# A change to a kernel

A Trainium2 kernel in Tile. Each change is traced through the code before it is run; then its result is given, and at the end why.

## The inputs

From the reference program:

~~~python
D_MODEL = 1024
BATCH = 1
SEQ = 256
DEPTH = 1
HEAD_DIM = 64
RWKV_HEADS = 8
RWKV_WIDTH = RWKV_HEADS * HEAD_DIM
MOBA_HEADS = 8
MOBA_WIDTH = MOBA_HEADS * HEAD_DIM
DECAY_LORA = 64
AAA_LORA = 64
GATE_LORA = 160
MOBA_BLOCK = 256
MOBA_TOPK = 3
Q_CHUNK = 64
ROT_DIM = HEAD_DIM // 4
ROPE_THETA = 500000.0
D_FF = 2816
CONV_WIDTH = 3
NORM_EPS = 1e-6
GN_EPS = 64e-5
N_BRANCH = 2
RWKV_IN = 3 * RWKV_WIDTH + DECAY_LORA + AAA_LORA + GATE_LORA
MOBA_IN = 3 * MOBA_WIDTH
GATE_IN = N_BRANCH * D_MODEL
IN_COLS = RWKV_IN + MOBA_IN + GATE_IN
kernel_name = 'hybrid_rwkv7_moba_convffn_block'
_drawn_inputs = setup_inputs
def setup_inputs(seed: int = 0) -> dict:
    key = jax.random.key(seed)
    ks = iter(jax.random.split(key, 32))
    L = DEPTH
    f32 = jnp.float32
    def nrm(shape, scale):
        return jax.random.normal(next(ks), shape, f32) * scale
    def unif(shape, lo, hi):
        return jax.random.uniform(next(ks), shape, f32, lo, hi)
    x = nrm((BATCH, SEQ, D_MODEL), 1.0)
    positions = jnp.broadcast_to(jnp.arange(SEQ, dtype=jnp.int32), (BATCH, SEQ))
    return {
        'x': x,
        'positions': positions,
        'norm1_g': 1.0 + nrm((L, D_MODEL), 0.02),
        'w_in': nrm((L, D_MODEL, IN_COLS), D_MODEL ** -0.5),
        'rwkv_mu': unif((L, RWKV_IN), 0.0, 1.0),
        'w_decay_up': nrm((L, DECAY_LORA, RWKV_WIDTH), 0.5 * DECAY_LORA ** -0.5),
        'decay_bias': unif((L, RWKV_WIDTH), -6.5, -1.5),
        'w_aaa_up': nrm((L, AAA_LORA, RWKV_WIDTH), 0.5 * AAA_LORA ** -0.5),
        'aaa_bias': nrm((L, RWKV_WIDTH), 0.1),
        'w_gate_up': nrm((L, GATE_LORA, RWKV_WIDTH), GATE_LORA ** -0.5),
        'rwkv_k_k': 0.85 + nrm((L, RWKV_WIDTH), 0.05),
        'rwkv_k_a': 1.0 + nrm((L, RWKV_WIDTH), 0.05),
        'rwkv_r_k': nrm((L, RWKV_HEADS, HEAD_DIM), 0.1),
        'rwkv_ln_g': 1.0 + nrm((L, RWKV_WIDTH), 0.02),
        'rwkv_ln_b': nrm((L, RWKV_WIDTH), 0.02),
        'q_norm_g': 1.0 + nrm((L, HEAD_DIM), 0.02),
        'k_norm_g': 1.0 + nrm((L, HEAD_DIM), 0.02),
        'w_branch_a': nrm((L, RWKV_WIDTH, D_MODEL), RWKV_WIDTH ** -0.5),
        'w_branch_b': nrm((L, MOBA_WIDTH, D_MODEL), MOBA_WIDTH ** -0.5),
        'w_out': nrm((L, D_MODEL, D_MODEL), D_MODEL ** -0.5),
        'norm2_g': 1.0 + nrm((L, D_MODEL), 0.02),
        'w_ffn_up': nrm((L, D_MODEL, 2 * D_FF), D_MODEL ** -0.5),
        'ffn_conv_w': nrm((L, CONV_WIDTH, D_FF), CONV_WIDTH ** -0.5),
        'ffn_conv_b': nrm((L, D_FF), 0.02),
        'w_ffn_down': nrm((L, D_FF, D_MODEL), D_FF ** -0.5),
    }
def setup_inputs(seed=0):
    import zlib
    import numpy as np
    out = dict(_drawn_inputs(seed))
    spreads = {}
    factors = {'norm1_g': 3.945,
     'w_decay_up': 8.0,
     'aaa_bias': 4.131,
     'rwkv_k_k': 30.566,
     'rwkv_k_a': 2.938,
     'rwkv_ln_g': 60.685,
     'rwkv_ln_b': 57.073,
     'q_norm_g': 29.251,
     'k_norm_g': 28.695,
     'norm2_g': 11.317,
     'ffn_conv_b': 16.134}
    for name, (base, spread) in spreads.items():
        noise = np.random.default_rng([zlib.crc32(name.encode()), seed]).standard_normal(out[name].shape)
        drawn = base * np.exp(spread * noise) if base else spread * noise
        out[name] = jnp.asarray(drawn.astype(out[name].dtype))
    for name, factor in factors.items():
        out[name] = (out[name] * factor).astype(out[name].dtype)
    return out
~~~

## The kernel

This version passes the check below. Parts that the changes do not touch are left out, as marked.

~~~python
import math
from contextlib import ExitStack
import numpy as np
import concourse.bass as bass
import concourse.tile as tile
from concourse import mybir
F32 = mybir.dt.float32
F32R = mybir.dt.float32r
I32 = mybir.dt.int32
AF = mybir.ActivationFunctionType
OP = mybir.AluOpType
AX = mybir.AxisListType
PSUM = bass.MemoryType.PSUM
DRAM = bass.MemoryType.DRAM
S = 256
D = 1024
H = 8
N = 64
CW = 512
DFF = 2816
RWKV_IN = 1824
MOBA0 = RWKV_IN
GATE0 = RWKV_IN + 3 * CW
ROT = 16
HALF = 8
NORM_EPS = 1e-6
GN_EPS = 64e-5
SLACK = {"chain": 1.7, "att": 1.4, "lv1": 2.5, "gn": 2.0}
DEC = math.exp(-0.5)
NEG = -3.0e38
def body(tc, x, positions, norm1_g, w_in, rwkv_mu, w_decay_up, decay_bias, w_aaa_up,
         aaa_bias, w_gate_up, k_k, k_a, r_k, ln_g, ln_b, q_norm_g, k_norm_g, w_branch_a,
         w_branch_b, w_out, norm2_g, w_up, conv_w, conv_b, w_down, out):
    nc = tc.nc
    act, dve, pool, pe = nc.scalar, nc.vector, nc.gpsimd, nc.tensor
    ctx = ExitStack()
    with ctx:
        cst = ctx.enter_context(tc.tile_pool(name="cst", bufs=1))
        wp = ctx.enter_context(tc.tile_pool(name="wp", bufs=1))
        sb = ctx.enter_context(tc.tile_pool(name="sb", bufs=1))
        ps = ctx.enter_context(tc.tile_pool(name="ps", bufs=1, space=PSUM))
        dr = ctx.enter_context(tc.tile_pool(name="dr", bufs=1, space=DRAM))
        joined = [False]
        NB4, NRAW, NHI, NLO = 10, 4, 4, 3
        def b8(name, shape):
            return sb.tile(shape, F32, name=name, tag="b8", bufs=5)
        def b4(name, shape=(128, 4, 256), dt=F32):
            return sb.tile(list(shape), dt, name=name, tag="b4", bufs=NB4)
        def by(name, shape=(128, 4, 256), dt=F32):
            return cst.tile(list(shape), dt, name=name, tag="by", bufs=4)
        def t1(name, shape=(128, 256), dt=F32):
            return sb.tile(list(shape), dt, name=name, tag="c1", bufs=8)
        def b2(name, shape, dt=F32):
            return sb.tile(shape, dt, name=name, tag="b2", bufs=9)
        def acc(name="acc"):
            return ps.tile([128, 512], F32, name=name, tag="acc", bufs=3)
        def chp(name="ch"):
            return ps.tile([128, 512], F32, name=name, tag="ch", bufs=3)
        def atp(name="at"):
            return ps.tile([128, 512], F32, name=name, tag="at", bufs=2)
        xr = x.rearrange("b s d -> (b s) d")
        def load_x():
            xs = []
            for t in range(2):
                xt = b4("x").rearrange("p a b -> p (a b)")
                for cs in (slice(0, 512), slice(512, 1024)):
                    nc.sync.dma_start(xt[:, cs], xr[t * 128:(t + 1) * 128, cs])
                xs.append(xt)
            return xs
        def rows(ap, n):
            return ap.rearrange("o d -> (o d)").rearrange("(n c) -> n c", c=128)
        p0 = t1("p0", (8, 128))
        p1 = t1("p1", (51, 128))
        p2 = t1("p2", (88, 128))
        mu1 = rwkv_mu[0]
        rk1 = r_k[0].rearrange("h n -> (h n)").rearrange("(n c) -> n c", c=128)
        x_sb = load_x()
        AR = b8("AR", [128, 16, 2, 64])
        ones = cst.tile([128, 512], mybir.dt.bfloat16, name="ones")
        idle = acc("idle")
        def keep_warm(n):
            for _ in range(n):
                pe.matmul(idle, ones[:, 0:128], ones, start=True, stop=True)
        jp = t1("jp", (128, 128), I32)
        jl = t1("jl", (128, 2, 64), I32)
        ident = cst.tile([128, 128], F32, name="ident")
        eps1 = cst.tile([128, 2], F32, name="eps1")
        warm = cst.tile([128, 1], F32, name="warm")
        gmask = cst.tile([128, 128], F32, name="gmask")
        bones = cst.tile([128, 128], F32, name="bones")
        rowf = cst.tile([128, 1], F32, name="rowf")
        cmask = cst.tile([128, 128], F32, name="cmask")
        rst = cst.tile([128, 4 * S], mybir.dt.bfloat16, name="rst")
        def late_consts():
            pool.memset(rst, 1.0)
            pool.memset(rst.rearrange("p (c i) -> p c i", i=64)[:, :, 0:1], 0.0)
            pool.memset(wgu[0:96, 1], 0.0)
            pool.memset(bones, 0.0)
            for q in range(2):
                pool.memset(bones[64 * q:64 * q + 64, 64 * q:64 * q + 64], 1.0)
            pool.tensor_scalar(gmask[:, 0:64], jl[:, 0], 0.0, None, op0=OP.is_gt)
            pool.tensor_scalar(gmask[:, 64:128], jl[:, 1], 0.0, None, op0=OP.is_ge)
            pool.tensor_scalar(cmask, jp, 0.0, NEG, op0=OP.is_gt, op1=OP.mult)
        def masks():
            dve.tensor_reduce(rowf, ident.rearrange("p (a b c) -> p a b c", a=4, b=2)[:, :, 1, :],
                              axis=AX.XY, op=OP.add)
        par = cst.tile([128, 59], F32, name="par")
        cpar = cst.tile([128, 88], F32, name="cpar")
        G1, MU, DB, AB, KK_, KA, RK, LG, LB, G2 = 0, 8, 23, 27, 31, 35, 39, 43, 47, 51
        omm = cst.tile([128, 15], F32, name="omm")
        omka = cst.tile([128, 4], F32, name="omka")
        def late_params():
            pt = atp("pt")
            pe.transpose(pt[:, 0:51], p1, ident[:51, :51])
            pe.transpose(pt[:, 64:152], p2, ident[:88, :88])
            dve.tensor_copy(par[:, 8:59], pt[:, 0:51])
            dve.tensor_copy(cpar, pt[:, 64:152])
            dve.tensor_scalar(omm, par[:, MU:MU + 15], -1.0, 1.0, op0=OP.mult, op1=OP.add)
            dve.tensor_scalar(omka, par[:, KA:KA + 4], -1.0, 1.0, op0=OP.mult, op1=OP.add)
        def col(i):
            return par[:, i:i + 1]
        wdu = cst.tile([128, CW], F32, name="wdu")
        wgu = cst.tile([128, 2, CW], F32, name="wgu")
        gqk = cst.tile([128, 2, 64], F32, name="gqk")
        posi = sb.tile([128, 2], I32, name="posi")
        loads, at_ = [], 0
        for r, n in ((mu1[0:1792].rearrange("(n c) -> n c", c=128), 14),
                     (mu1[1696:1824].rearrange("(n c) -> n c", c=128), 1),
                     (rows(decay_bias, 4), 4), (rows(aaa_bias, 4), 4), (rows(k_k, 4), 4), (rows(k_a, 4), 4),
                     (rk1, 4), (rows(ln_g, 4), 4), (rows(ln_b, 4), 4), (rows(norm2_g, 8), 8)):
            loads.append((p1[at_:at_ + n], r))
            at_ += n
        loads += [(p2[0:66], conv_w[0].rearrange("w (n c) -> (w n) c", c=128)), (p2[66:88], rows(conv_b, 22)),
                  (wdu[0:64], w_decay_up[0]), (wdu[64:128], w_aaa_up[0]),
                  (wgu[:, 0], w_gate_up[0, 0:128]), (wgu[96:128, 1], w_gate_up[0, 128:160])]
        for i, g in enumerate((q_norm_g, k_norm_g)):
            loads.append((gqk[:, i], bass.AP(tensor=g.tensor, offset=g.offset, ap=[[0, 128], [1, 64]])))
        loads.append((posi, positions[0].rearrange("(t p) -> p t", p=128)))
        def small_loads(n):
            for _ in range(n):
                nc.gpsimd.dma_start(*loads.pop(0))
        last_exp, last_tanh = [], []
        trig = cst.tile([128, 2, 2, HALF], F32, name="trig")
        def rope_tables():
            ang = sb.tile([128, 2, 2, HALF], F32, name="ang")
            posf = sb.tile([128, 2], F32, name="posf")
            dve.tensor_copy(posf, posi)
            inv = sb.tile([128, HALF], F32, name="inv")
# ... lines 149 to 153 left out
            turns = sb.tile([128, 2, 2, HALF], F32, name="turns")
            MAGIC = 12582912.0
            dve.tensor_scalar(turns[:, 0], ang[:, 0], 1.0 / (2 * math.pi), None, op0=OP.mult)
            dve.tensor_scalar(turns[:, 1], turns[:, 0], 0.25, None, op0=OP.add)
            dve.tensor_scalar(turns, turns, MAGIC, None, op0=OP.add)
            dve.tensor_scalar(turns, turns, MAGIC, None, op0=OP.subtract)
            c1 = 6.28125
            c2 = float(np.float32(round((2 * math.pi - c1) * 2 ** 20) / 2 ** 20))
# ... lines 162 to 165 left out
            dve.tensor_scalar(ang[:, 1], ang[:, 1], math.pi / 2, None, op0=OP.add)
            dve.tensor_scalar(ang, ang, 3.1415925, -3.1415925, op0=OP.min, op1=OP.max)
            with tc.issue_after(last_exp[0]):
                act.activation(trig, ang, AF.Sin)
        queue, raws, halves, ready = [], [], [], []
        def load_next(first=False):
            if queue:
                ap = queue.pop(0)
                k, c = ap.shape[1], ap.shape[2]
                raw = wp.tile([128, 1024], F32, name="raw", tag="raw", bufs=NRAW)
                rv = raw[:, :k * c].rearrange("p (k c) -> p k c", k=k)
                for ks in ((slice(0, 2), slice(2, 4)) if first else (slice(0, k),)):
                    nc.sync.dma_start(rv[:, ks], ap[:, ks])
                raws.append((raw, k, c))
        nhi = [0]
        def split_hi():
            if raws:
                nhi[0] += 1
                eng = dve if nhi[0] in (4, 5, 6) else act
                raw, k, c = raws.pop(0)
                hi = wp.tile([128, 1024], F32R, name="whi", tag="whi", bufs=NHI)
                if eng is act:
                    act.copy(hi[:, :k * c], raw[:, :k * c])
                else:
                    eng.tensor_copy(hi[:, :k * c], raw[:, :k * c])
                halves.append((raw, hi, k, c))
        def split_lo(eng=dve):
            if halves:
                raw, hi, k, c = halves.pop(0)
                n = k * c
                lo = wp.tile([128, 1024], F32R, name="wlo", tag="wlo", bufs=NLO)
                eng.tensor_tensor(lo[:, :n], raw[:, :n], hi[:, :n].bitcast(F32), op=OP.subtract)
                ready.append((hi[:, :n].rearrange("p (k c) -> p k c", k=k),
                              lo[:, :n].rearrange("p (k c) -> p k c", k=k)))
                load_next()
        def weights(n=1):
            w = ready.pop(0)
            for _ in range(n):
                split_lo()
                split_hi()
            return w
        win = w_in[0].rearrange("(k p) c -> p k c", p=128)
        def run(gen):
            for _ in gen:
                pass
        def wst(o, n, xh, xl):
            nk, k0 = xh.shape[1], 0
            while k0 < nk:
                wh, wl = weights()
                kb = wh.shape[1]
                for m in range(n):
                    om, ms = o[:, m * 256:m * 256 + 256], slice(m * 128, m * 128 + 128)
                    for k in range(kb):
                        pe.matmul(om, wh[:, k, ms], xh[:, k0 + k], start=k0 + k + m == 0, stop=False,
                                  skip_group_check=True)
                        pe.matmul(om, wh[:, k, ms], xl[:, k0 + k], start=False, stop=False,
                                  skip_group_check=True)
                    for k in range(kb):
                        pe.matmul(om, wl[:, k, ms], xh[:, k0 + k], start=False,
                                  stop=k0 + k == nk - 1 and m == n - 1, skip_group_check=True)
                    yield 0.33 * kb, 0
                k0 += kb
        def xst(ps_, xh, xl, ahead=False):
            nk, k0 = xh.shape[1], 0
            kb = 1024 // ps_[0].shape[1]
            while k0 < nk:
                wh, wl = weights({nk - 2 * kb: 2, nk - kb: 0}.get(k0, 1) if ahead else 1)
                kb = wh.shape[1]
                for t in range(2):
                    ts = slice(t * 128, t * 128 + 128)
                    for k in range(kb):
                        K = k0 + k
                        pe.matmul(ps_[t], xh[:, K, ts], wh[:, k], start=K == 0, stop=False)
                        pe.matmul(ps_[t], xl[:, K, ts], wh[:, k], start=False, stop=False)
                    for k in range(kb):
                        K = k0 + k
                        pe.matmul(ps_[t], xh[:, K, ts], wl[:, k], start=False, stop=K == nk - 1)
                    yield 0.65 * kb, 0
                k0 += kb
# ... lines 245 to 248 left out
        def kh(ap, c0, n):
            kb = 1024 // n
            return [ap[:, k:k + kb, c0:c0 + n] for k in range(0, ap.shape[1], kb)]
        queue += kh(win, 1536, 256) + kh(win, 1696, 128)
        for c, n in ((512, 256), (768, 256), (0, 256), (256, 256), (MOBA0, CW), (1024, 256), (1280, 256),
                     (MOBA0 + CW, CW), (GATE0 + D, 256), (MOBA0 + 2 * CW, CW), (GATE0 + D + 256, 256),
                     (GATE0 + D + 512, 256), (GATE0 + D + 768, 256)):
            queue += kh(win, c, n)
        for j in range(4):
            queue += kh(win, GATE0 + 256 * j, 256)
        for br in (1, 0):
            for j in range(4):
                queue += kh(wb[br], 256 * j, 256)
        WCUT = (0, 512, 1024)
        for c0, c1 in zip(WCUT, WCUT[1:]):
            queue += kh(wo, c0, c1 - c0)
        for j in range(11):
            queue += kh(wu, 256 * j, 256) + kh(wu, DFF + 256 * j, 256)
            if j:
                queue += [wd[:, 2 * j - 2:2 * j - 1, :], wd[:, 2 * j - 1:2 * j, :]]
        queue += [wd[:, 20:21, :], wd[:, 21:22, :]]
        hx = cst.tile([128, 8, 2, S], F32R, name="hx", tag="hx")
        hh, hl = hx[:, :, 0], hx[:, :, 1]
        def first_steps():
            for i in range(NRAW):
                load_next(i == 0)
            dve.memset(ones, 1.0)
            dve.memset(eps1[:, 0:1], NORM_EPS)
            dve.memset(eps1[:, 1:2], GN_EPS)
            keep_warm(8)
            nc.scalar.dma_start(p0, rows(norm1_g, 8))
            pool.iota(jp, pattern=[[1, 128]], base=0, channel_multiplier=-1)
            pool.tensor_scalar(ident, jp, 0.0, None, op0=OP.is_equal)
            for q in range(2):
                pool.iota(jl[64 * q:64 * q + 64], pattern=[[0, 2], [1, 64]], base=0, channel_multiplier=-1)
            small_loads(11)
            act.activation(warm, eps1[:, 0:1], AF.Sqrt)
            ss = sb.tile([128, 2, 2], F32, name="ss1")
            rs = sb.tile([128, 2], F32, name="rs1")
            pts = [(chp if j < 3 else atp)("xt").rearrange("p (k t c) -> p k t c", k=2, t=2) for j in range(4)]
            def at(k):
                return pts[k // 4 * 2 + k % 2][:, k % 4 // 2]
            for t in range(2):
                xn = [b2("xn1", [128, 512]) for _ in range(2)]
                for hf in range(2):
                    act.activation(xn[hf], x_sb[t][:, hf * 512:hf * 512 + 512], AF.Square,
                                   accum_out=ss[:, t, hf:hf + 1])
                    if hf == 0:
                        dve.tensor_scalar(ss[:, t, 0:1], ss[:, t, 0:1], 1.0 / D, NORM_EPS,
                                          op0=OP.mult, op1=OP.add)
                act.activation(rs[:, t:t + 1], ss[:, t, 1:2], AF.Sqrt, scale=1.0 / D, bias=ss[:, t, 0:1])
                dve.reciprocal(rs[:, t:t + 1], rs[:, t:t + 1])
                for hf in range(2):
                    src = x_sb[t][:, hf * 512:hf * 512 + 512]
                    if t and hf:
                        act.activation(xn[hf], src, AF.Copy, scale=rs[:, t:t + 1])
                    else:
                        dve.tensor_scalar(xn[hf], src, rs[:, t:t + 1], None, op0=OP.mult)
                if t == 0:
                    pt = atp("pt")
                    pe.transpose(pt[:, 0:8], p0, ident[:8, :8])
                    keep_warm(2)
                    dve.tensor_copy(par[:, 0:8], pt[:, 0:8])
                for k in (0, 2, 1, 3, 4, 6, 5, 7):
                    pe.transpose(at(k)[:, t], xn[k // 4][:, k % 4 * 128:k % 4 * 128 + 128], ident)
                if t == 0:
                    keep_warm(2)
            def high(k):
                act.activation(hh[:, k], at(k).rearrange("p t c -> p (t c)"), AF.Copy, scale=col(G1 + k))
            def low(k):
                dve.scalar_tensor_tensor(hl[:, k], at(k).rearrange("p t c -> p (t c)"), col(G1 + k),
                                         hh[:, k].bitcast(F32), op0=OP.mult, op1=OP.subtract)
            raw, k, c = raws.pop(0)
            hi = wp.tile([128, 1024], F32R, name="whi", tag="whi", bufs=NHI)
            halves.append((raw, hi, k, c))
            for k in range(6):
                high(k)
            for k in range(2):
                dve.tensor_copy(hi[:, k * 512:k * 512 + 512], raw[:, k * 512:k * 512 + 512])
                low(k)
            split_lo(pool)
            small_loads(len(loads))
            split_hi()
            high(6)
            high(7)
            for k in range(2, 8):
                low(k)
            split_lo()
            split_hi()
            p = acc()
            for b in range(2):
                w, wl = ready.pop(0)
                for k in range(4):
                    K = 4 * b + k
                    for i, xx in enumerate((hh, hl)):
                        for m in range(2):
                            pe.matmul(p[:, m * 256:m * 256 + 256], w[:, k, m * 128:m * 128 + 128], xx[:, K],
                                      start=K + i + m == 0, stop=False, skip_group_check=True)
                for k in range(4):
                    for m in range(2):
                        pe.matmul(p[:, m * 256:m * 256 + 256], wl[:, k, m * 128:m * 128 + 128],
                                  hh[:, 4 * b + k], start=False, stop=b == 1 and k == 3 and m == 1,
                                  skip_group_check=True)
            late_params()
            split_lo()
            split_hi()
            act.activation(warm, eps1[:, 0:1], AF.Sigmoid)
            late_consts()
            return p
        E = mybir.EngineType
        with tc.manual_schedule(engines={E.PE, E.Activation, E.DVE, E.Pool}):
            p = first_steps()
        def shift(dst, p, i):
            act.activation(dst, p, AF.Copy, scale=omm[:, i:i + 1])
            dve.scalar_tensor_tensor(dst[:, 1:S], p[:, 0:S - 1], col(MU + i), dst[:, 1:S],
                                     op0=OP.mult, op1=OP.add)
        def proj2():
            p = acc()
            yield from wst(p, 2, hh, hl)
            return p
        def now(gen):
            while True:
                try:
                    next(gen)
                except StopIteration as e:
                    return e.value
        xwa = t1("xwa")
        xg = b2("xg", [128, 2, S])
        shift(xwa, p[:, 0:256], 12)
        act.activation(xwa[0:64], xwa[0:64], AF.Tanh)
        shift(xg[:, 0], p[:, 256:512], 13)
        p = acc()
        run(wst(p, 1, hh, hl))
        shift(xg[:, 1], p[:, 0:256], 14)
        def flat(t):
            return t.rearrange("p a b -> p (a b)")
        def ch16(t):
            return t.rearrange("p a (c i) -> p (a c) i", i=64)
        def ch4(t):
            return t.rearrange("p a (c i) -> p a c i", i=64)
        def bsl(q):
            return slice(64 * (1 - q), 64 * (1 - q) + 64)
        def half(q):
            return slice(64 * q, 64 * q + 64)
        zs = {}
        done = {}
        yah = []
        PAR = ((0, half(0)), (1, half(1)))
        QA = ((0, 0), (1, 1), (0, 1), (1, 0))
        def gslot(ct, c=0):
            return 8 * (ct % 2) + 4 * (ct // 2) + c
        def proj4(nm, i0):
            z = b4("z" + nm)
            for j in range(2):
                p = yield from proj2()
                for i in range(2):
                    shift(z[:, 2 * j + i], p[:, i * 256:(i + 1) * 256], i0 + 2 * j + i)
            zs[nm] = z
        def need(nm, d):
            while nm not in d:
                yield 0, 0.5
        def chain():
            sg, av, kp = b4("sg"), b4("av"), b4("kp")
            pw = [[(chp if j else atp)() for _ in range(2)] for j in range(2)]
            for ct in range(4):
                for n, lo_ in enumerate((0, 64)):
                    pe.matmul(pw[ct // 2][n][:, ct % 2 * 256:ct % 2 * 256 + 256],
                              wdu[lo_:lo_ + 64, ct * 128:(ct + 1) * 128],
                              xwa[lo_:lo_ + 64], start=True, stop=True)
            for ct in range(4):
# ... lines 419 to 424 left out
            L = by("L")
# ... lines 426 to 432 left out
            PC = cst.tile([128, 4, 4], F32, name="PC")
# ... lines 434 to 469 left out
            KB = cst.tile([128, 2112], F32, name="KB", tag="KB")
            def kbv(q, a):
                return KB[:, 64 * q:64 * q + 2048].rearrange("p (u a i) -> p u a i", a=2, i=64)[:, :, a]
            def kb(q, u):
                return KB[half(q), 128 * u + 64 * q:128 * u + 64 * q + 128]
# ... lines 475 to 489 left out
            G = [b8(f"G{q}", [128, 16, 128]) for q in range(2)]
            d1 = dr.tile([128, 256], F32, name="d1")
            d2 = dr.tile([8, 2, 16, 256], F32, name="d2")
            Tb = sb.tile([128, 16, 16], F32, name="Tb")
            def banks(nm):
                return [[(chp if j else atp)(nm) for _ in range(2)] for j in range(2)]
# ... lines 496 to 530 left out
            tmp = sb.tile([128, 64], F32, name="tmp")
# ... lines 532 to 541 left out
            X = b4("X", (128, 16, 64))
# ... lines 543 to 558 left out
            VU = b8("VU", [128, 4, 2, 4, 64])
# ... lines 560 to 604 left out
            def quad(side, h):
                return slice(64 * side + 32 * h, 64 * side + 32 * h + 32)
            def two_banks(nm, n):
                return [chp(nm)[:, 0:8 * n].rearrange("p (u n) -> p u n", n=n) for _ in range(2)]
# ... lines 609 to 616 left out
            P = b2("P", [128, 2, 8, 32])
# ... lines 618 to 649 left out
            P = b2("P", [128, 2, 8, 32])
# ... lines 651 to 665 left out
            def group_norm():
                for c in range(4):
# ... lines 668 to 670 left out
                    st = sb.tile([128, 3, 4], F32, name="st", tag="st", bufs=2)
# ... lines 672 to 701 left out
                def two(nm):
                    return [chp(nm).rearrange("p (a n) -> p a n", a=8) for _ in range(2)]
# ... lines 704 to 755 left out
        def finish_qk(p, i, t):
# ... lines 757 to 762 left out
            r2 = sb.tile([128, 8], F32, name="r2", tag="r2", bufs=2)
# ... lines 764 to 769 left out
            ro = sb.tile([128, 4, 8, HALF], F32, name="ro", tag="ro", bufs=2)
# ... lines 771 to 779 left out
        def flat3(t):
            return t.rearrange("p h n -> p (h n)")
        def attention():
# ... lines 783 to 797 left out
            sc1 = cst.tile([128, 2112], F32, name="sc1", tag="KB")[:, 0:2048].rearrange("p (h k) -> p h k", k=256)
# ... lines 799 to 812 left out
            def softmax(t, j, nh, sc):
                nk = 128 * (t + 1)
                mx = sb.tile([128, nh], F32, name="mx", tag="mx", bufs=2)
                dve.tensor_reduce(mx, sc, axis=AX.X, op=OP.max)
                dve.tensor_scalar(mx, mx, -0.125, None, op0=OP.mult)
                sm = sb.tile([128, nh], F32, name="sm", tag="sm", bufs=2)
                for h in range(nh):
                    act.activation(sc[:, h], sc[:, h], AF.Exp, scale=0.125, bias=mx[:, h:h + 1],
                                   accum_out=sm[:, h:h + 1])
                dve.reciprocal(sm, sm)
                dve.tensor_tensor(sc, sc, sm[:, :, None].to_broadcast([128, nh, nk]), op=OP.mult)
            def turned_w(t, j, nh, sc):
                pTs = []
                for g in range(2):
                    pp = atp("ppt")
                    pT = b2("pT", [128, 512])
                    for i in range(4):
                        h, b = g * nh // 2 + i // (t + 1), i % (t + 1)
                        pe.transpose(pp[:, i * 128:i * 128 + 128], sc[:, h, b * 128:b * 128 + 128], ident)
                    act.copy(pT, pp)
                    pTs.append(pT)
                return pTs
            def weighted(t, pTs):
                po = atp("po").rearrange("p (i c) -> p i c", i=4)
                for ct in range(4):
                    for b in range(t + 1):
                        for q, hs in PAR:
                            n = (2 * ct + q) * (t + 1) + b
                            pe.matmul(po[hs, ct], qkv[2][:, b, 2 * ct + q],
                                      pTs[n // 4][:, n % 4 * 128:n % 4 * 128 + 128],
                                      start=ct + b == 0, stop=ct == 3 and b == t, skip_group_check=True)
                hv = ybh[:, :, t * 128:t * 128 + 128]
                act.copy(hv, po)
                dve.tensor_tensor(ybl[:, :, t * 128:t * 128 + 128], po, hv.bitcast(F32), op=OP.subtract)
# ... lines 847 to 864 left out
        def gates(br, j):
            if j % 2 == 0:
                gt2 = b4("gt", (128, 2, 512))
                gts[br][j:j + 2] = gt2[:, 0], gt2[:, 1]
            p = yield from proj2()
            last_tanh[:] = [act.activation(gts[br][j], p, AF.Tanh, scale=0.5).ins]
        mhl = []
        def branch(br, yh, yl):
            for j in range(4):
                p = acc()
                yield from wst(p, 2, yh, yl)
                gt = gts[br][j]
                dve.scalar_tensor_tensor(gt, gt, 1.0, p, op0=OP.add, op1=OP.mult)
                if br == 0:
                    mh, ml = mhl
                    dve.tensor_tensor(gt, gt, gts[1][j], op=OP.add)
                    hv = mh[:, 2 * j:2 * j + 2].rearrange("p a c -> p (a c)")
                    act.activation(hv, gt, AF.Copy, scale=0.5)
                    dve.scalar_tensor_tensor(ml[:, 2 * j:2 * j + 2].rearrange("p a c -> p (a c)"),
                                             gt, 0.5, hv.bitcast(F32), op0=OP.mult, op1=OP.subtract)
        def bulk():
            yield from proj4("k", 4)
            yield from proj4("r", 0)
            def attention_input(i):
                qkv.append(b4("qkv", (128, 2, 8, 64)))
                ps_ = [acc(), acc()]
                yield from xst(ps_, hh, hl)
                for t in range(2):
                    finish_qk(ps_[t], i, t)
# ... lines 894 to 911 left out
        while threads:
            th = next((h for h in threads if h[2] <= now_t), None)
            if th is None:
                th = min(threads, key=lambda h: h[2])
                now_t = th[2]
            try:
# ... lines 918 to 922 left out
            except StopIteration:
                done[th[0]] = True
                threads.remove(th)
        x_sb = load_x()
        mhl += [sb.tile([128, 8, S], F32R, name=n, tag="b8", bufs=5) for n in ("mh", "ml")]
        run(branch(0, *yah))
        mh, ml = mhl
        hx = cst.tile([128, 8, 2, S], F32R, name="hx", tag="hx")
        hh, hl = hx[:, :, 0], hx[:, :, 1]
        ss = sb.tile([128, 2, 2], F32, name="ss2")
        rs = sb.tile([128, 2], F32, name="rs2")
        rsb = t1("rsb")
        def turned(k0, k1):
            for k in range(k0, k1, 2):
                p = (chp if k < 6 else atp)("xt").rearrange("p (k t c) -> p k t c", k=2, t=2)
                for t in range(2):
                    for i in range(2):
                        pe.transpose(p[:, i, t], x_sb[t][:, (k + i) * 128:(k + i) * 128 + 128], ident)
                for i in range(2):
                    pk = p[:, i].rearrange("p t c -> p (t c)")
                    a = act.activation(hh[:, k + i], pk, AF.Copy, scale=col(G2 + k + i)).ins
                    d = dve.scalar_tensor_tensor(hl[:, k + i], pk, col(G2 + k + i), hh[:, k + i].bitcast(F32),
                                                 op0=OP.mult, op1=OP.subtract).ins
            return a, d
        for i, (c0, c1) in enumerate(zip(WCUT, WCUT[1:])):
            cs = slice(c0, c1)
            ps_ = [acc()[:, 0:c1 - c0] for _ in range(2)]
            run(xst(ps_, mh, ml, c1 == D))
            for t in range(2):
                dve.tensor_tensor(x_sb[t][:, cs], x_sb[t][:, cs], ps_[t], op=OP.add)
            mid = turned(c0 // 128, c1 // 128)
            with tc.issue_after(mid[0]):
                for t in range(2):
                    junk = b2("junk", [128, 512])
                    act.activation(junk[:, 0:c1 - c0], x_sb[t][:, cs], AF.Square, accum_out=ss[:, t, i:i + 1])
        def token_scale():
            rx = t1("rx2", (128, 2, 128))
            p = atp("prs")
            for t in range(2):
                dve.tensor_reduce(rs[:, t:t + 1], ss[:, t], axis=AX.X, op=OP.add)
            act.activation(rs, rs, AF.Sqrt, scale=1.0 / D, bias=eps1[:, 0:1])
            dve.reciprocal(rs, rs)
            dve.tensor_copy(rx, rs[:, :, None].to_broadcast([128, 2, 128]))
            for t in range(2):
                pe.transpose(p[:, t * 128:t * 128 + 128], rx[:, t], ident)
            act.copy(rsb, p[:, 0:S])
        def up():
            ps_ = [acc(), acc()]
            for k0 in (0, 4):
                wh, wl = weights()
                for m in range(2):
                    ms = slice(m * 128, m * 128 + 128)
                    for k in range(4):
                        pe.matmul(ps_[m], wh[:, k, ms], hx[:, k0 + k].rearrange("p a s -> p (a s)"),
                                  start=k0 + k == 0, stop=False, skip_group_check=True)
                    for k in range(4):
                        pe.matmul(ps_[m][:, 0:S], wl[:, k, ms], hh[:, k0 + k], start=False,
                                  stop=k0 + k == 7, skip_group_check=True)
            return ps_
        def summed(dst, p):
            dve.tensor_reduce(dst, p.rearrange("p (a s) -> p s a", a=2), axis=AX.X, op=OP.add)
        def down(j, hb):
            for i in range(2):
                wh, wl = weights()
                st = j == 0 and i == 0
                for f in range(4):
                    t, hf = divmod(f, 2)
                    ts = slice(t * 128, t * 128 + 128)
                    cs = slice(hf * 512, hf * 512 + 512)
                    pe.matmul(fin[f], hb[:, 0, i, ts], wh[:, 0, cs], start=st, stop=False,
                              skip_group_check=f == 3)
                    pe.matmul(fin[f], hb[:, 1, i, ts], wh[:, 0, cs], start=False, stop=False,
                              skip_group_check=f == 3)
                    pe.matmul(fin[f], hb[:, 0, i, ts], wl[:, 0, cs], start=False, stop=False,
                              skip_group_check=f == 3)
        prev = []
        for j in range(11):
            hb = b4("hb", (128, 2, 2, 256), F32R)
            if j == 0:
                with tc.issue_after(mid[0]), tc.issue_after(mid[1]):
                    pa = up()
                    token_scale()
                fin = [chp("f0"), chp("f1"), chp("f2"), atp("f3")]
            else:
                pa = up()
# ... lines 1008 to 1054 left out
_INS = ['x', 'positions', 'norm1_g', 'w_in', 'rwkv_mu', 'w_decay_up', 'decay_bias', 'w_aaa_up',
# ... lines 1056 to 1058 left out
def kernel(**inputs):
# ... lines 1060 to 1063 left out
    for name in _INS:
        a = np.ascontiguousarray(inputs[name])
        arrays[f"in_{name}_dram"] = a
        args.append(nc.dram_tensor(f"in_{name}_dram", a.shape, mybir.dt.from_np(a.dtype),
                                   kind="ExternalInput").ap())
    args.append(nc.dram_tensor("out_0_dram", (1, S, D), F32, kind="ExternalOutput").ap())
# ... lines 1070 to 1074 left out
~~~

## The check

Each version is built for the chip and then run in the instruction-level simulator with its race detector on. The run must end, and the outputs must be finite and agree with the reference within bounds. A version can fail by a data race, a semaphore race, a deadlock, NaN or inf, wrong values, a read of memory that it has not written, or a refusal by the build. The simulator fills memory that was never written with NaN and refuses most reads of bytes that still belong to an earlier tile. Tile gives a tile its slot at its first write; tiles of one tag take their slots in the order in which the code first writes them, while other ready work may be reordered; a deadlock over slots is found when the kernel is built.

## Change 1, to the kernel above

~~~diff
--- before.py
+++ after.py
@@ -59,28 +59,25 @@
         def atp(name="at"):
             return ps.tile([128, 512], F32, name=name, tag="at", bufs=2)
         xr = x.rearrange("b s d -> (b s) d")
-        def load_x():
+        def load_x(eng):
             xs = []
             for t in range(2):
                 xt = b4("x").rearrange("p a b -> p (a b)")
                 for cs in (slice(0, 512), slice(512, 1024)):
-                    nc.sync.dma_start(xt[:, cs], xr[t * 128:(t + 1) * 128, cs])
+                    eng[t].dma_start(xt[:, cs], xr[t * 128:(t + 1) * 128, cs])
                 xs.append(xt)
             return xs
         def rows(ap, n):
             return ap.rearrange("o d -> (o d)").rearrange("(n c) -> n c", c=128)
         p0 = t1("p0", (8, 128))
-        p1 = t1("p1", (51, 128))
-        p2 = t1("p2", (88, 128))
+        p1 = t1("p1", (43, 128))
+        p2 = t1("p2", (96, 128))
         mu1 = rwkv_mu[0]
         rk1 = r_k[0].rearrange("h n -> (h n)").rearrange("(n c) -> n c", c=128)
-        x_sb = load_x()
+        x_sb = load_x((nc.sync, nc.scalar))
+        nc.sync.dma_start(p0, rows(norm1_g, 8))
         AR = b8("AR", [128, 16, 2, 64])
         ones = cst.tile([128, 512], mybir.dt.bfloat16, name="ones")
-        idle = acc("idle")
-        def keep_warm(n):
-            for _ in range(n):
-                pe.matmul(idle, ones[:, 0:128], ones, start=True, stop=True)
         jp = t1("jp", (128, 128), I32)
         jl = t1("jl", (128, 2, 64), I32)
         ident = cst.tile([128, 128], F32, name="ident")
@@ -104,19 +101,21 @@
         def masks():
             dve.tensor_reduce(rowf, ident.rearrange("p (a b c) -> p a b c", a=4, b=2)[:, :, 1, :],
                               axis=AX.XY, op=OP.add)
-        par = cst.tile([128, 59], F32, name="par")
-        cpar = cst.tile([128, 88], F32, name="cpar")
-        G1, MU, DB, AB, KK_, KA, RK, LG, LB, G2 = 0, 8, 23, 27, 31, 35, 39, 43, 47, 51
+        par = cst.tile([128, 51], F32, name="par")
+        cpar = cst.tile([128, 96], F32, name="cpar")
+        G1, MU, DB, AB, KK_, KA, RK, LG, LB = 0, 8, 23, 27, 31, 35, 39, 43, 47
         omm = cst.tile([128, 15], F32, name="omm")
         omka = cst.tile([128, 4], F32, name="omka")
         def late_params():
             pt = atp("pt")
-            pe.transpose(pt[:, 0:51], p1, ident[:51, :51])
-            pe.transpose(pt[:, 64:152], p2, ident[:88, :88])
-            dve.tensor_copy(par[:, 8:59], pt[:, 0:51])
-            dve.tensor_copy(cpar, pt[:, 64:152])
+            pe.transpose(pt[:, 0:43], p1, ident[:43, :43])
+            dve.tensor_copy(par[:, 8:51], pt[:, 0:43])
             dve.tensor_scalar(omm, par[:, MU:MU + 15], -1.0, 1.0, op0=OP.mult, op1=OP.add)
             dve.tensor_scalar(omka, par[:, KA:KA + 4], -1.0, 1.0, op0=OP.mult, op1=OP.add)
+        def mlp_params():
+            pt = atp("pt")
+            pe.transpose(pt[:, 0:96], p2, ident[:96, :96])
+            dve.tensor_copy(cpar, pt[:, 0:96])
         def col(i):
             return par[:, i:i + 1]
         wdu = cst.tile([128, CW], F32, name="wdu")
@@ -127,15 +126,16 @@
         for r, n in ((mu1[0:1792].rearrange("(n c) -> n c", c=128), 14),
                      (mu1[1696:1824].rearrange("(n c) -> n c", c=128), 1),
                      (rows(decay_bias, 4), 4), (rows(aaa_bias, 4), 4), (rows(k_k, 4), 4), (rows(k_a, 4), 4),
-                     (rk1, 4), (rows(ln_g, 4), 4), (rows(ln_b, 4), 4), (rows(norm2_g, 8), 8)):
+                     (rk1, 4), (rows(ln_g, 4), 4), (rows(ln_b, 4), 4)):
             loads.append((p1[at_:at_ + n], r))
             at_ += n
-        loads += [(p2[0:66], conv_w[0].rearrange("w (n c) -> (w n) c", c=128)), (p2[66:88], rows(conv_b, 22)),
-                  (wdu[0:64], w_decay_up[0]), (wdu[64:128], w_aaa_up[0]),
+        loads += [(wdu[0:64], w_decay_up[0]), (wdu[64:128], w_aaa_up[0]),
                   (wgu[:, 0], w_gate_up[0, 0:128]), (wgu[96:128, 1], w_gate_up[0, 128:160])]
         for i, g in enumerate((q_norm_g, k_norm_g)):
             loads.append((gqk[:, i], bass.AP(tensor=g.tensor, offset=g.offset, ap=[[0, 128], [1, 64]])))
         loads.append((posi, positions[0].rearrange("(t p) -> p t", p=128)))
+        loads += [(p2[0:66], conv_w[0].rearrange("w (n c) -> (w n) c", c=128)), (p2[66:88], rows(conv_b, 22)),
+                  (p2[88:96], rows(norm2_g, 8))]
         def small_loads(n):
             for _ in range(n):
                 nc.gpsimd.dma_start(*loads.pop(0))
@@ -168,11 +168,14 @@
             with tc.issue_after(last_exp[0]):
                 act.activation(trig, ang, AF.Sin)
         queue, raws, halves, ready = [], [], [], []
-        def load_next(first=False):
-            if queue:
+        skipped = [0]
+        def load_next(first=False, early=False):
+            if skipped[0]:
+                skipped[0] -= 1
+            elif queue:
                 ap = queue.pop(0)
                 k, c = ap.shape[1], ap.shape[2]
-                raw = wp.tile([128, 1024], F32, name="raw", tag="raw", bufs=NRAW)
+                raw = b4("raw", (128, 1024)) if early else wp.tile([128, 1024], F32, name="raw", tag="raw", bufs=NRAW)
                 rv = raw[:, :k * c].rearrange("p (k c) -> p k c", k=k)
                 for ks in ((slice(0, 2), slice(2, 4)) if first else (slice(0, k),)):
                     nc.sync.dma_start(rv[:, ks], ap[:, ks])
@@ -181,7 +184,7 @@
         def split_hi():
             if raws:
                 nhi[0] += 1
-                eng = dve if nhi[0] in (4, 5, 6) else act
+                eng = act
                 raw, k, c = raws.pop(0)
                 hi = wp.tile([128, 1024], F32R, name="whi", tag="whi", bufs=NHI)
                 if eng is act:
@@ -270,24 +273,31 @@
         hx = cst.tile([128, 8, 2, S], F32R, name="hx", tag="hx")
         hh, hl = hx[:, :, 0], hx[:, :, 1]
         def first_steps():
-            for i in range(NRAW):
-                load_next(i == 0)
+            for i in range(2 * NRAW):
+                load_next(i == 0, early=i >= NRAW)
+                if i == 2:
+                    for _ in range(2):
+                        nc.sync.dma_start(*loads.pop(9))
+            skipped[0] = NRAW
             dve.memset(ones, 1.0)
             dve.memset(eps1[:, 0:1], NORM_EPS)
             dve.memset(eps1[:, 1:2], GN_EPS)
+            p = acc("idle")
+            def keep_warm(n):
+                for _ in range(n):
+                    pe.matmul(p, ones[:, 0:128], ones, start=True, stop=True)
             keep_warm(8)
-            nc.scalar.dma_start(p0, rows(norm1_g, 8))
             pool.iota(jp, pattern=[[1, 128]], base=0, channel_multiplier=-1)
             pool.tensor_scalar(ident, jp, 0.0, None, op0=OP.is_equal)
             for q in range(2):
                 pool.iota(jl[64 * q:64 * q + 64], pattern=[[0, 2], [1, 64]], base=0, channel_multiplier=-1)
-            small_loads(11)
+            small_loads(8)
             act.activation(warm, eps1[:, 0:1], AF.Sqrt)
             ss = sb.tile([128, 2, 2], F32, name="ss1")
             rs = sb.tile([128, 2], F32, name="rs1")
-            pts = [(chp if j < 3 else atp)("xt").rearrange("p (k t c) -> p k t c", k=2, t=2) for j in range(4)]
+            bk = [b("xt") for b in (chp, chp, chp, atp, atp, acc, acc)]
             def at(k):
-                return pts[k // 4 * 2 + k % 2][:, k % 4 // 2]
+                return bk[min(k, 6)][:, 0 if k < 7 else 256:256 if k < 7 else 512]
             for t in range(2):
                 xn = [b2("xn1", [128, 512]) for _ in range(2)]
                 for hf in range(2):
@@ -305,53 +315,63 @@
                     else:
                         dve.tensor_scalar(xn[hf], src, rs[:, t:t + 1], None, op0=OP.mult)
                 if t == 0:
-                    pt = atp("pt")
-                    pe.transpose(pt[:, 0:8], p0, ident[:8, :8])
+                    pt = bk[5][:, 256:264]
+                    pe.transpose(pt, p0, ident[:8, :8])
                     keep_warm(2)
-                    dve.tensor_copy(par[:, 0:8], pt[:, 0:8])
-                for k in (0, 2, 1, 3, 4, 6, 5, 7):
-                    pe.transpose(at(k)[:, t], xn[k // 4][:, k % 4 * 128:k % 4 * 128 + 128], ident)
+                    dve.tensor_copy(par[:, 0:8], pt)
+                for k in (0, 1, 2, 3, 4, 6, 7, 5):
+                    pe.transpose(at(k)[:, t * 128:t * 128 + 128], xn[k // 4][:, k % 4 * 128:k % 4 * 128 + 128],
+                                 ident)
                 if t == 0:
                     keep_warm(2)
             def high(k):
-                act.activation(hh[:, k], at(k).rearrange("p t c -> p (t c)"), AF.Copy, scale=col(G1 + k))
+                if k in (1, 3):
+                    dve.tensor_scalar(hh[:, k], at(k), col(G1 + k), None, op0=OP.mult)
+                else:
+                    act.activation(hh[:, k], at(k), AF.Copy, scale=col(G1 + k))
             def low(k):
-                dve.scalar_tensor_tensor(hl[:, k], at(k).rearrange("p t c -> p (t c)"), col(G1 + k),
-                                         hh[:, k].bitcast(F32), op0=OP.mult, op1=OP.subtract)
-            raw, k, c = raws.pop(0)
-            hi = wp.tile([128, 1024], F32R, name="whi", tag="whi", bufs=NHI)
-            halves.append((raw, hi, k, c))
-            for k in range(6):
+                dve.scalar_tensor_tensor(hl[:, k], at(k), col(G1 + k), hh[:, k].bitcast(F32),
+                                         op0=OP.mult, op1=OP.subtract)
+            w = []
+            for b, eng in enumerate((pool, dve)):
+                raw, k, c = raws.pop(0)
+                hi = wp.tile([128, 1024], F32R, name="whi", tag="whi", bufs=NHI)
+                lo = wp.tile([128, 1024], F32R, name="wlo", tag="wlo", bufs=NLO)
+                w.append((raw, hi, lo))
+            def parts(b, eng, low_):
+                raw, hi, lo = w[b]
+                for i in range(2):
+                    cs = slice(512 * i, 512 * i + 512)
+                    if low_:
+                        eng.tensor_tensor(lo[:, cs], raw[:, cs], hi[:, cs].bitcast(F32), op=OP.subtract)
+                    else:
+                        eng.tensor_copy(hi[:, cs], raw[:, cs])
+            parts(0, pool, False)
+            for k in (0, 1, 2, 3):
                 high(k)
-            for k in range(2):
-                dve.tensor_copy(hi[:, k * 512:k * 512 + 512], raw[:, k * 512:k * 512 + 512])
+            parts(1, dve, False)
+            for k in (4, 5, 6, 7):
+                high(k)
+            parts(0, pool, True)
+            parts(1, pool, True)
+            for k in range(8):
                 low(k)
-            split_lo(pool)
-            small_loads(len(loads))
             split_hi()
-            high(6)
-            high(7)
-            for k in range(2, 8):
-                low(k)
+            split_hi()
+            split_lo()
             split_lo()
             split_hi()
-            p = acc()
-            for b in range(2):
-                w, wl = ready.pop(0)
-                for k in range(4):
-                    K = 4 * b + k
-                    for i, xx in enumerate((hh, hl)):
-                        for m in range(2):
-                            pe.matmul(p[:, m * 256:m * 256 + 256], w[:, k, m * 128:m * 128 + 128], xx[:, K],
-                                      start=K + i + m == 0, stop=False, skip_group_check=True)
+            def first(b, lo_, xx):
+                wv = w[b][lo_ + 1].rearrange("p (k c) -> p k c", k=4)
                 for k in range(4):
                     for m in range(2):
-                        pe.matmul(p[:, m * 256:m * 256 + 256], wl[:, k, m * 128:m * 128 + 128],
-                                  hh[:, 4 * b + k], start=False, stop=b == 1 and k == 3 and m == 1,
+                        pe.matmul(p[:, m * 256:m * 256 + 256], wv[:, k, m * 128:m * 128 + 128], xx[:, 4 * b + k],
+                                  start=lo_ + b + k + m == 0 and xx is hh, stop=lo_ + b + k + m == 6,
                                   skip_group_check=True)
+            for b, lo_, xx in ((0, 0, hh), (1, 0, hh), (0, 0, hl), (0, 1, hh), (1, 0, hl), (1, 1, hh)):
+                first(b, lo_, xx)
             late_params()
-            split_lo()
-            split_hi()
+            small_loads(len(loads))
             act.activation(warm, eps1[:, 0:1], AF.Sigmoid)
             late_consts()
             return p
@@ -923,7 +943,8 @@
             except StopIteration:
                 done[th[0]] = True
                 threads.remove(th)
-        x_sb = load_x()
+        mlp_params()
+        x_sb = load_x((nc.sync, nc.sync))
         mhl += [sb.tile([128, 8, S], F32R, name=n, tag="b8", bufs=5) for n in ("mh", "ml")]
         run(branch(0, *yah))
         mh, ml = mhl
@@ -940,8 +961,8 @@
                         pe.transpose(p[:, i, t], x_sb[t][:, (k + i) * 128:(k + i) * 128 + 128], ident)
                 for i in range(2):
                     pk = p[:, i].rearrange("p t c -> p (t c)")
-                    a = act.activation(hh[:, k + i], pk, AF.Copy, scale=col(G2 + k + i)).ins
-                    d = dve.scalar_tensor_tensor(hl[:, k + i], pk, col(G2 + k + i), hh[:, k + i].bitcast(F32),
+                    a = act.activation(hh[:, k + i], pk, AF.Copy, scale=cpar[:, 88 + k + i:89 + k + i]).ins
+                    d = dve.scalar_tensor_tensor(hl[:, k + i], pk, cpar[:, 88 + k + i:89 + k + i], hh[:, k + i].bitcast(F32),
                                                  op0=OP.mult, op1=OP.subtract).ins
             return a, d
         for i, (c0, c1) in enumerate(zip(WCUT, WCUT[1:])):
~~~

### Trace

1. The diff, hunk by hunk.
   - `load_x(eng)`: two b4 tiles, with queues chosen per tile. `p1` is 43 rows and `p2` 96, both tag c1. `p0` is now loaded from the sync queue. The `idle` tile leaves the outer scope.
   - `par` has 51 columns, `cpar` 96. `late_params` transposes `p1` only, and the new `mlp_params` transposes `p2`.
   - `loads` loses norm2 from the `p1` part. The three `p2` loads move to the end.
   - `load_next` gains `skipped` and `early` (raw tiles in tag b4). `split_hi` always uses ACT.
   - `first_steps`: eight prefetches, two `loads.pop(9)`, `small_loads(8)`, banks `bk`, hand-made splits in `w`, the matmul function `first`, and `small_loads(len(loads))` placed after `late_params()`.
   - Tail: `mlp_params()` runs before the second `load_x`, and `turned` scales by `cpar[:, 88 + k + i:89 + k + i]`.

2. Parameter rows. The lengths passed to `p1` are 14, 1, 4, 4, 4, 4, 4, 4, 4, which is nine entries and 43 rows. That matches `t1("p1", (43, 128))` and `par[:, 8:51]`. MU=8 covers 8..22 and LB=47 covers 47..50. `p2` gets 66 + 22 + 8 = 96 rows, and norm2 is at columns 88..95, as `turned` indexes it. The shapes close.

3. Who writes each row of `p1` before `late_params` reads it? At the start `loads` holds:
   - 0..8: the `p1` entries (mu, mu tail, decay, aaa, k_k, k_a, r_k, ln_g, ln_b);
   - 9, 10: wdu; 11, 12: wgu; 13, 14: gqk; 15: posi; 16..18: `p2`.

   At `i == 2` the line `nc.sync.dma_start(*loads.pop(9))` runs twice. The first takes `wdu[0:64]`. Index 9 is then `wdu[64:128]`, and the second takes that. Seventeen entries remain, the first nine still `p1`.

   `small_loads(8)` pops from the front: mu -> 0:14, mu tail -> 14:15, decay -> 15:19, aaa -> 19:23, k_k -> 23:27, k_a -> 27:31, r_k -> 31:35, ln_g -> 35:39. After eight pops the front of the list is `(p1[39:43], rows(ln_b, 4))`.

4. Is that ninth entry issued before the transpose? Between `small_loads(8)` and `late_params()` the new `first_steps` has no other pop of `loads`. The removed `small_loads(len(loads))` stood among the splits, before `late_params()`. The added one follows it: `late_params()` then `small_loads(len(loads))`.

   `late_params` runs `pe.transpose(pt[:, 0:43], p1, ident[:43, :43])`, which reads all 43 partitions. Rows 39..42 have no writer ahead of it in the code. Tile derives dependencies from code order, so the later ln_b load is a write after that read and is made to wait for it. The order is certain, not a race.

   The old version passed 11 there: ten `p1` entries and one `p2` entry, with the rest issued before `late_params()`. The old count was therefore complete.

5. What do rows 39..42 hold at that moment? Tag c1 has 8 slots. The c1 tiles written up to this point are `p0`, `p1`, `jp` and `jl`, four in all (`p2` is written later). No earlier tile can have left finite data in `p1`'s slot, so the bytes were never written and the simulator holds NaN there.

   The Trainium skill's tensor-engine page describes a PE transpose as `in.T @ identity`. If evaluated as products, NaN times 0 puts NaN into every column of `pt[:, 0:43]`. If moved as data, columns 39..42 carry it. Either way `dve.tensor_copy(par[:, 8:51], pt[:, 0:43])` reads NaN at least in the columns for `par[:, 47:51]`, which is LB, the group-norm bias. With product evaluation it is also in the columns for MU, from which `omm` is made and which `shift` uses at once.

6. Could something fail in the build first? PSUM:
   - `p` plus two `acc` in `bk` are 3 of 3; ch is 3 of 3; at is 2 of 2.
   - `late_params` takes an at slot after `low(3)` or `low(4)`. Those precede its DVE copy and do not depend on it.
   - `pt = bk[5][:, 256:264]` shares a bank with `at(5)` at 0:256; the columns are disjoint and transposes do not accumulate. `at(6)` and `at(7)` split bank 6 at 256.

   These close.

7. SBUF slots inside the manual schedule:
   - whi: two in `w`, two from `split_hi`, and a fifth from the last `split_hi` on ACT, against NHI=4. The fifth waits for matmuls of `first` reading `hi0`. Those need `high` (ACT and DVE, earlier on those queues), `low` (DVE, earlier) and the Pool splits.
   - wlo: the second `split_lo` is the fourth against NLO=3. It waits for `first(0, 1, hh)`, whose inputs are all ahead on DVE and Pool.

   Neither wait closes a cycle.

8. Raw tiles. Eight are fetched, four of them in b4, so b4 holds 2 + 4 of 10. The two in `w` make no `load_next`, and `skipped` absorbs four further calls. After `first_steps` there are 2 ready, 1 in halves, 3 in raws and 2 skips left. Three `weights()` calls later it is 2 ready, 1 in halves and 1 in raws, steady, and the queue keeps its order. Later b4 and c1 demand, with `p2` held until `mlp_params`, depends partly on omitted lines (the chain, bulk), so it stays open.

9. The first projection. `start` is true only for `lo_`, b, k, m all 0 with `xx is hh`; the page on PSUM says this clears the bits of the whole bank on the written quadrants, so m=1 overwrites and then accumulates, despite the warm-up matmuls. `stop` at sum 6 is only the last matmul. The six terms are hi·hh twice, hi·hl twice and lo·hh twice, as before. Pool touches only SBUF (`raw`, `hi`, `lo`), and the PSUM reads of `at(k)` go to ACT and DVE. This closes.

10. Other moved loads. wgu, gqk and posi are issued at the end of `first_steps`, ahead in code of their printed later readers; `wgu[0:96, 1]` and the DMA's `96:128` are disjoint. The `p2` loads precede `mlp_params()`. `mlp_params` precedes `turned`. All close.

11. Weighing. One fault is certain on every schedule: `small_loads(8)` leaves the ninth `p1` load behind the transpose that needs it, so NaN enters `pt[:, 0:43]`. Since the bytes were never any tile's, they hold the simulator's NaN and not another tile's data. A report as an unwritten read is the nearest alternative. The forecast is a failure by NaN on the way, in the parameter transpose or the values derived from it.

Verdict before the run: it produces NaN or inf (chance of passing: 3 in 100).

### Result

The version produced NaN or inf.

~~~text
NonfiniteError: pt_282 has 512 nan elements, 9.30232558139535%
~~~

## Trying a fix

Steps 3 to 5 found this fault. `pt_282` is the `pt[:, 0:43]` transpose output: 128 × 43 = 5504 elements, of which 512 = 128 × 4 is 9.302 percent, the four ln_b columns. The repair must issue nine `p1` loads before `late_params()`, hence `small_loads(9)`.

~~~diff
--- before.py
+++ after.py
@@ -292,5 +292,5 @@
             for q in range(2):
                 pool.iota(jl[64 * q:64 * q + 64], pattern=[[0, 2], [1, 64]], base=0, channel_multiplier=-1)
-            small_loads(8)
+            small_loads(9)
             act.activation(warm, eps1[:, 0:1], AF.Sqrt)
             ss = sb.tile([128, 2, 2], F32, name="ss1")
~~~

Nine loads write 14 + 1 + 7 × 4 = 43 rows of `p1` before its transpose; the rest still follow `late_params()`. The early DMA takes no new tile. The failing version had already been built, so its slots closed and one moved load should not reopen them. What remains is a race or wrong values that the early stop hid, for instance in the hand-made splits or in omitted lines, but the trace found the hand-made splits consistent. Chance of passing: 88 in 100.

The patched version passed the check.

The run confirms that all 43 columns of `pt` are finite once the ninth load goes ahead of the transpose, and that no second fault shows in the check; the patched version was not run on a chip. The patch cures the fault. It gives up only the later issue of `ln_b`: the other late loads stay behind `late_params()`, and the printed code shows no other place to mend.

## Why change 1 failed

The rule comes from the code and the checker: every row that a transpose reads must be loaded ahead of it in code order, since Tile makes a later load wait for the reader. Before the change, `small_loads(11)` issued all ten `p1` entries of that version.

A chip would be harmed too: the code transposes whatever those bytes held into `par[:, 47:51]`, the group-norm bias, and does not transpose `ln_b` again. Not run.

The trace in hindsight. Steps 3 to 5 decided it. Step 7 is false in one detail: the inputs of `first(0, 1, hh)` are not all from DVE and Pool, since `high(0)` and `high(2)` write `hh` on ACT. Those stand ahead on ACT's queue too, so its conclusion that no wait closes a cycle holds.

Step 5 left two ways open, "evaluated as products" or "moved as data". The count of NaN elements settles it for the simulator: only four columns of `pt` were hit, so MU and `omm` were not.

Step 8 left later b4 and c1 demand open because of omitted lines. The patched version differs only in the count passed to `small_loads` and ran to the end, which settles that doubt, and the slot waits of steps 6 and 7, for the check.

To carry over. When loads are popped from a shared list by index and by count, replay the list by hand and confirm that every row a later transpose reads is issued before it in code order. Do so above all when a final "issue the rest" call moves behind that reader.
